# A change to a kernel

A Trainium2 kernel in Tile for eight cores. Each change is traced through the code before it is run; then its result is given, and at the end why.

## The inputs

From the reference program:

~~~python
D_MODEL = 1024
BATCH = 1
SEQ = 512
DEPTH = 2
GRID_W = 64
NA_HEADS = 8
NA_HEAD_DIM = 64
NA_WIDTH = NA_HEADS * NA_HEAD_DIM
NA_ROWS = 8
NA_COLS = 16
Q_BLOCK_COLS = 16
KEY_BAND_COLS = Q_BLOCK_COLS + NA_COLS
N_COL_BLOCKS = GRID_W // Q_BLOCK_COLS
F_GROUPS = 4
F_GROUP_DIM = 128
F_WIDTH = F_GROUPS * F_GROUP_DIM
IN_COLS = 3 * NA_WIDTH + F_WIDTH + 2 * D_MODEL
D_FF = 2816
RMS_EPS = 1e-6
kernel_name = "hybrid_na_fnet_macaron_encoder"
_drawn_inputs = setup_float32
def setup_float32(seed: int = 0) -> dict:
    key = jax.random.key(0)
    ks = jax.random.split(key, 20)
    L, D, F = DEPTH, D_MODEL, D_FF
    def w(k, shape, fan_in, mult=1.0):
        return jax.random.normal(k, shape, jnp.float32) * (mult * fan_in ** -0.5)
    def gain(k, shape):
        return 1.0 + 0.05 * jax.random.normal(k, shape, jnp.float32)
    return {
        "x": jax.random.normal(ks[0], (BATCH, SEQ, D), jnp.float32),
        "ffn1_norm": gain(ks[1], (L, D)),
        "ffn1_w_in": w(ks[2], (L, D, 2 * F), D),
        "ffn1_w_out": w(ks[3], (L, F, D), F),
        "mix_norm": gain(ks[4], (L, D)),
        "mix_w_in": w(ks[5], (L, D, IN_COLS), D),
        "mix_gate_bias": 0.1 * jax.random.normal(ks[6], (L, 2, D), jnp.float32),
        "na_rpb": 0.5 * jax.random.normal(ks[7], (L, NA_HEADS, 2 * NA_ROWS - 1, 2 * NA_COLS - 1), jnp.float32),
        "na_w_out": w(ks[8], (L, NA_WIDTH, D), NA_WIDTH),
        "f_w_out": w(ks[9], (L, F_WIDTH, D), F_WIDTH),
        "mix_w_o": w(ks[10], (L, D, D), D),
        "ffn2_norm": gain(ks[11], (L, D)),
        "ffn2_w_in": w(ks[12], (L, D, 2 * F), D),
        "ffn2_w_out": w(ks[13], (L, F, D), F),
        "final_norm": gain(ks[14], (D,)),
    }
def setup_float32(seed=0):
    import zlib
    import numpy as np
    out = dict(_drawn_inputs(seed))
    spreads = {}
    factors = {'mix_gate_bias': 2.792}
    for name, (base, spread) in spreads.items():
        noise = np.random.default_rng([zlib.crc32(name.encode()), seed]).standard_normal(out[name].shape)
        drawn = base * np.exp(spread * noise) if base else spread * noise
        out[name] = __import__('jax').numpy.asarray(drawn.astype(out[name].dtype))
    for name, factor in factors.items():
        out[name] = (out[name] * factor).astype(out[name].dtype)
    return out
def setup_inputs():
    return {k: jnp.asarray(v).astype(jnp.bfloat16) for k, v in setup_float32(0).items()}
~~~

## The kernel

This version passes the check below.

~~~python
import numpy as np
import ml_dtypes
from concourse import mybir
from concourse import bass
ALU = mybir.AluOpType
ACT = mybir.ActivationFunctionType
AX = mybir.AxisListType
BF = mybir.dt.bfloat16
F32 = mybir.dt.float32
F32R = mybir.dt.float32r
G8 = [list(range(8))]
NT, D, DFF, FS = 512, 1024, 2816, 352
EPS = 1e-6
def input_shard_spec():
    ax = ("core_a", "core_b", "hbm")
    col = (None, None, ax)
    return {
        "mix_norm": (None, ax),
        "ffn2_norm": (None, ax),
        "final_norm": (ax,),
        "mix_gate_bias": col,
        "na_rpb": (None, ax, None, None),
        "na_w_out": col,
        "f_w_out": col,
        "mix_w_o": col,
    }
def _consts():
    bf = ml_dtypes.bfloat16
    s = np.arange(NT)
    t = (s % 8) * 64 + s // 8
    ang = 2.0 * np.pi * ((t[:, None] * t[None, :]) % NT) / NT
    ct = (np.cos(ang) / np.sqrt(512.0)).reshape(4, 128, NT).transpose(1, 0, 2)
    st = (np.sin(ang) / np.sqrt(512.0)).reshape(4, 128, NT).transpose(1, 0, 2)
    dft = np.concatenate([ct, st], axis=1)
    e = np.arange(128)
    ad = 2.0 * np.pi * ((e[:, None] * e[None, :]) % 128) / 128
    cd = np.cos(ad) / np.sqrt(128.0)
    sd = -np.sin(ad) / np.sqrt(128.0)
    dd = np.stack([np.concatenate([cd[:, 0:64], sd[:, 0:64]], 1), np.concatenate([cd[:, 64:], sd[:, 64:]], 1)], 1)
    ident = np.eye(128)
    anti = np.eye(128)[::-1]
    mask = np.zeros((128, 3, 32, 8))
    for pi, off in enumerate((0, -8, -16)):
        j = (0, 1, 3)[pi]
        for p in range(128):
            q = 127 - p
            qcol = 16 * j + q // 8
            kcol = qcol - q // 8 + off + np.arange(32)
            ws = min(max(qcol - 8, 0), 48)
            ok = (kcol >= ws) & (kcol < ws + 16)
            mask[p, pi] = np.where(ok, 0.0, -1e30)[:, None]
    kperm = np.r_[8:24, 0:8, 24:32]
    mask[:, 1] = mask[:, 1][:, kperm]
    small = np.concatenate(
        [ident, anti, dd.reshape(128, 256), mask.reshape(128, 768)], axis=1
    )
    return dft.astype(bf), small.astype(bf), ident.astype(np.float32)
def kernel(tc, ins, outs):
    nc = tc.nc
    dft_np, small_np, _ = _consts()
    dft_d = nc.inline_tensor(dft_np, name="c_dft")
    small_d = nc.inline_tensor(small_np, name="c_small")
    from contextlib import ExitStack
    with ExitStack() as es:
        wp = es.enter_context(tc.sbuf_pool(name="wp", bufs=1))
        rp = es.enter_context(tc.sbuf_pool(name="rp", bufs=1))
        sp = es.enter_context(tc.sbuf_pool(name="sp", bufs=2))
        ps = es.enter_context(tc.psum_pool(name="ps", bufs=1))
        dp = es.enter_context(tc.tile_pool(name="dp", bufs=1, space=bass.MemoryType.DRAM))
        def mmtile(shape, dt=F32, name="mm"):
            return ps.tile(shape, dt, name=name, tag="mm", bufs=3)
        def wotile(shape, dt=F32, name="wo"):
            return ps.tile(shape, dt, name=name, tag="wo", bufs=4)
        rowg = wp.tile([8, 128], BF, name="rowg")
        identt = wp.tile([128, 128], BF, name="ident")
        from concourse.masks import make_identity
        make_identity(nc, identt[:])
        ident = identt[:]
        xins = [rp.tile([128, 2, D], BF, name=f"xin{h}", tag=f"yr{h}") for h in range(2)]
        xv = ins["x"][0].rearrange("(r i c) f -> i c r f", r=8, i=4, c=16)
        nc.sync.dma_start(out=xins[0][:, 0, 0:512], in_=xv[0][:, :, 0:512])
        nc.scalar.dma_start(out=xins[0][:, 1, 0:512], in_=xv[1][:, :, 0:512])
        nc.sync.dma_start(out=xins[0][:, 0, 512:1024], in_=xv[0][:, :, 512:1024])
        nc.scalar.dma_start(out=rowg[:], in_=ins["ffn1_norm"][0].rearrange("(k p) -> k p", p=128))
        nc.scalar.dma_start(out=xins[0][:, 1, 512:1024], in_=xv[1][:, :, 512:1024])
        pid = nc.sync.partition_id()
        win, wr, wo01, wo2 = {}, {}, {}, {}
        queue = []
        def pump(us, anchor):
            while queue and us > 0:
                cost, f, _ = queue.pop(0)
                d = f()
                us -= cost
                tc.add_manual_dep(d.ins, anchor.ins.name, mybir.DependencyInfo(mybir.DependencyClass.Sync, mybir.DependencyReason.DATA), reason="pace")
        def q(dst, src, cost=1.0):
            queue.append((cost, lambda: nc.sync.dma_start(out=dst, in_=src()), dst.tensor.name))
        def need(ap):
            left = [n for _, _, n in queue]
            assert ap.tensor.name not in left, (ap.tensor.name, left)
        def load_win(key, l):
            src = ins[f"{key}_w_in"][l].rearrange("(k p) (h f) -> p k h f", p=128, h=2)
            w = wp.tile([128, 8, 2 * FS], BF, name=f"win_{key}_{l}", tag="win", bufs=3)
            win[key, l] = w
            for kk in range(2):
                ks = slice(4 * kk, 4 * kk + 4)
                q(w[:, ks, 0:FS], lambda ks=ks: src[:, ks, 0, bass.ds(pid * FS, FS)], 1.08)
            if (key, l) == ("ffn1", 0):
                for kk in range(2):
                    ks = slice(4 * kk, 4 * kk + 4)
                    q(w[:, ks, FS : 2 * FS], lambda ks=ks: src[:, ks, 1, bass.ds(pid * FS, FS)], 1.08)
                return
            q(w[:, :, 448:704], lambda: src[:, :, 1, bass.ds(pid * FS, 256)], 1.5)
            q(w[:, :, 384:448], lambda: src[:, :, 1, bass.ds(pid * FS + 256, 64)], 0.73)
            q(w[:, :, 352:384], lambda: src[:, :, 1, bass.ds(pid * FS + 320, 32)], 0.36)
        def load_wr(key, l):
            t = wp.tile([128, 3, D], BF, name=f"wr_{key}_{l}", tag="wr", bufs=3)
            wr[key, l] = t
            src = ins[f"{key}_w_out"][l]
            for m in range(2):
                q(t[:, m, :], lambda m=m: src[bass.ds(pid * FS + 128 * m, 128), :], 0.73)
            q(t[0:96, 2, :], lambda: src[bass.ds(pid * FS + 256, 96), :], 0.55)
        def load_wc(key, l):
            so = ins[f"{key}_w_out"][l].rearrange("(r d) f -> d r f", r=8)
            a = wp.tile([128, 8, 2, 128], BF, name=f"wo01_{key}_{l}")
            b = wp.tile([96, 8, 128], BF, name=f"wo2_{key}_{l}")
            for m in range(2):
                q(a[:, :, m, :], lambda m=m: so[128 * m : 128 * m + 128][:, :, bass.ds(pid * 128, 128)], 1.46)
            q(b[:], lambda: so[256:352][:, :, bass.ds(pid * 128, 128)], 1.1)
            wo01[key, l], wo2[key, l] = a, b
        wvu, wqk, wg, naw, wf, wo = {}, {}, {}, {}, {}, {}
        dft = wp.tile([128, 8, NT], BF, name="dft")
        def load_mix(l):
            src = ins["mix_w_in"][l].rearrange("(k p) n -> p k n", p=128)
            vu = wp.tile([128, 8, 128], BF, name=f"wvu{l}")
            qk = wp.tile([128, 8, 128], BF, name=f"wqk{l}")
            g = wp.tile([128, 8, 2, 128], BF, name=f"wg{l}")
            for dst, off in ((qk[:, :, 0:64], 0), (qk[:, :, 64:128], 512), (vu[:, :, 0:64], 1024), (vu[:, :, 64:128], 1536)):
                q(dst, lambda off=off: src[:, :, off : off + 512][:, :, bass.ds(pid * 64, 64)], 0.73)
                if l == 0 and off > 0:
                    load_small2(off // 512 - 1)
            for s in range(2):
                q(g[:, :, s, :], lambda s=s: src[:, :, 2048 + 1024 * s : 3072 + 1024 * s][:, :, bass.ds(pid * 128, 128)], 1.46)
                if l == 0:
                    load_raw(0, 2 * s, 2 * s + 2)
            if l == 0:
                q(small[:], lambda: small_d[:, 128:1280], 0.9)
            f = wp.tile([128, 4, 128], BF, name=f"wf{l}")
            q(f[:], lambda: ins["f_w_out"][l].rearrange("(g e) f -> e g f", e=128), 0.73)
            na = wp.tile([128, 8, 128], BF, name=f"naw{l}")
            q(na[0:64], lambda: ins["na_w_out"][l].rearrange("(r d) f -> d r f", r=8), 0.73)
            if l == 0:
                load_raw(0, 4, 8)
            if l == 0:
                for s in range(4):
                    q(dft[:, 2 * s : 2 * s + 2, :], lambda s=s: dft_d[:, 2 * s : 2 * s + 2, :], 0.75)
            o = wp.tile([128, 8, 128], BF, name=f"wo{l}")
            q(o[:], lambda: ins["mix_w_o"][l].rearrange("(k p) f -> p k f", p=128), 1.46)
            wvu[l], wqk[l], wg[l], naw[l], wf[l], wo[l] = vu, qk, g, na, f, o
        biasm = {}
        gfb = wp.tile([128, 128], BF, name="gfb")
        cols = wp.tile([128, 9], F32, name="cols")
        colq = wp.tile([128, 9], F32, name="colq")
        hb = wp.tile([128, 4], F32, name="hb")
        identf = wp.tile([128, 128], F32, name="identf")
        small = wp.tile([128, 1152], BF, name="small")
        anti = small[:, 0:128]
        dd = small[:, 128:384].rearrange("p (h m) -> p h m", h=2)
        mask = small[:, 384:1152].rearrange("p (a c u) -> p a c u", a=3, u=8)
        rows = wp.tile([9, 128], BF, name="rows")
        raws = [rp.tile([128, 8, 48], BF, name=f"raw{l}") for l in range(2)]
        scr = dp.tile([1, 1024], BF, name="scr")
        xown = rp.tile([128, 4, 128], BF, name="xown", tag="ar02")
        def load_small():
            q(rows[0:2, :], lambda: ins["mix_norm"][:, :], 0.2)
            q(rows[2:4, :], lambda: ins["ffn2_norm"][:, :], 0.2)
            q(rows[4:8, :], lambda: ins["mix_gate_bias"].rearrange("l g f -> (l g) f"), 0.2)
            q(rows[8:9, :], lambda: ins["ffn1_norm"][1:2, bass.ds(pid * 128, 128)], 0.2)
        def load_small2(i):
            rflat = ins["na_rpb"].rearrange("l o a b -> o (l a b)")
            lo, n = ((16, 930), (0, 16), (946, 78))[i]
            q(scr[0:1, lo : lo + n], lambda: rflat[:, 0:n], 0.2)
        def load_raw(l, lo=0, hi=8):
            base = scr[0:1, :]
            for r in range(lo, hi):
                q(raws[l][r:128:8, :, :], lambda r=r: bass.AP(base.tensor, base.offset + l * 465 + r * 31, [[1, 16], [31, 8], [1, 48]]), 0.08)
        def prep_cols():
            need(rows[:])
            pcol = ps.tile([128, 9], BF, name="pcol", tag="st")
            nc.tensor.transpose(pcol[:], rows[:], ident[0:9, 0:9])
            nc.vector.tensor_copy(cols[:], pcol[:])
            nc.vector.tensor_scalar(out=hb[:], in0=cols[:, 4:8], scalar1=0.5, scalar2=None, op0=ALU.mult)
            nc.vector.tensor_scalar(out=colq[:, 0:2], in0=cols[:, 0:2], scalar1=0.5, scalar2=None, op0=ALU.mult)
            nc.vector.tensor_scalar(out=colq[:, 2:4], in0=cols[:, 2:4], scalar1=0.5, scalar2=None, op0=ALU.mult)
            nc.vector.tensor_scalar(out=colq[:, 8:9], in0=cols[:, 8:9], scalar1=0.5, scalar2=None, op0=ALU.mult)
        def prep_bias(l, pis=(0, 1, 2)):
            if 0 in pis:
                need(raws[l][:])
                need(small[:])
                biasm[l] = wp.tile([128, 3, 32, 8], BF, name=f"bm{l}")
            bm = biasm[l]
            for pi in pis:
                off = -8 * pi
                rv = raws[l][:, :, 16 + off : 48 + off].rearrange("p u k -> p k u")
                if pi == 1:
                    pieces = ((0, 16, rv[:, 8:24, :]), (16, 24, rv[:, 0:8, :]), (24, 32, rv[:, 24:32, :]))
                else:
                    pieces = ((0, 32, rv),)
                for lo, hi, v in pieces:
                    nc.vector.tensor_tensor(out=bm[:, pi, lo:hi, :], in0=v, in1=mask[:, pi, lo:hi, :], op=ALU.add)
        load_win("ffn1", 0)
        for _ in range(4):
            queue.pop(0)[1]()
        for i in (2, 3):
            nc.sync.dma_start(out=xins[1][:, i - 2, :], in_=xv[i])
        load_wr("ffn1", 0)
        for _ in range(3):
            queue.pop(0)[1]()
        xo = ins["x"][0].rearrange("(r i c) f -> i c r f", r=8, i=4, c=16)
        for i in range(4):
            q(xown[:, i, :], lambda i=i: xo[i][:, :, bass.ds(pid * 128, 128)], 0.4)
        load_small()
        for _ in range(8):
            queue.pop(0)[1]()
        load_mix(0)
        n0 = len(queue)
        load_win("ffn2", 0)
        load_wr("ffn2", 0)
        big = queue[n0:]
        del queue[n0:]
        load_raw(1)
        tiny = queue[n0:]
        del queue[n0:]
        wo_load = queue.pop()
        queue.append(big.pop(3))
        queue.append(tiny.pop(0))
        queue.append(wo_load)
        for i, e in enumerate(big):
            queue.append(e)
            if tiny:
                queue.append(tiny.pop(0))
        load_win("ffn1", 1)
        load_wr("ffn1", 1)
        load_mix(1)
        load_win("ffn2", 1)
        load_wc("ffn2", 1)
        q(gfb[:], lambda: ins["final_norm"][:].partition_broadcast(128), 0.3)
        onesc = wp.tile([128, 1], BF, name="onesc")
        nc.vector.memset(onesc[:], 1.0 / D)
        onesm = wp.tile([128, 128], F32R, name="onesm")
        nc.vector.memset(onesm[:].bitcast(F32), 1.0)
        mhalf = wp.tile([128, 2], F32, name="mhalf")
        nc.vector.memset(mhalf[:], -0.5)
        warm = wp.tile([128, 1], F32, name="warm")
        nc.scalar.activation(warm[:], onesc[:], ACT.Silu)
        class Rx:
            pass
        def rx_tiles():
            r = Rx()
            r.x = [rp.tile([128, 8, 256], BF, name=f"xr{h}", tag=f"xr{h}", bufs=2) for h in range(2)]
            r.s = [rp.tile([128, 8, 2], F32, name=f"sr{h}", tag=f"sr{h}", bufs=2) for h in range(2)]
            r.ss = [None, None]
            r.outs = [t[:] for t in r.x + r.s]
            return r
        def send(cc, sem, dst, src):
            inc = cc.remote_dma_broadcast_einops(dst, src, remote_sem=sem, repeat="R p f -> S p R f")
            cc.wait_inc(sem, inc, acquire=[dst])
        xT = wp.tile([128, NT], F32, name="xT")
        def xhalf(h):
            return xT[:, h * 256 : h * 256 + 256]
        def prescale(h, g):
            xg = sp.tile([128, 256], F32, name="xg")
            nc.scalar.activation(xg[:], xhalf(h), ACT.Copy, scale=cols[:, g : g + 1])
            return xg
        def emit_x(cc, sems, rx, h, g, po, xg, fac):
            np_ = len(sems) - 1
            w = 256 // np_
            for j in range(np_):
                js = slice(j * w, j * w + w)
                xs = sp.tile([128, w], BF, name="xs", tag="xs", bufs=3)
                nc.vector.scalar_tensor_tensor(out=xs[:], in0=po[j % len(po)][:, (j // len(po)) * w : (j // len(po)) * w + w], scalar=colq[:, g : g + 1], in1=xg[:, js], op0=ALU.mult, op1=ALU.add)
                send(cc, sems[j], rx.x[h][:, :, js], xs[:])
            xh = xhalf(h)
            pw_ = 256 // len(po)
            for j in range(len(po)):
                xj = xh[:, j * pw_ : j * pw_ + pw_]
                nc.vector.scalar_tensor_tensor(out=xj, in0=po[j][:, 0:pw_], scalar=fac, in1=xj, op0=ALU.mult, op1=ALU.add)
            sq = sp.tile([128, 256], BF, name="sq")
            nc.scalar.activation(sq[:], xh, ACT.Square)
            def stats():
                pst = ps.tile([128, 2], F32, name="pst", tag="st")
                for i in range(2):
                    nc.tensor.matmul(pst[:, i : i + 1], sq[:, i * 128 : i * 128 + 128], onesc[:], start=True, stop=True)
                sts = sp.tile([128, 2], F32, name="sts")
                nc.vector.tensor_scalar(out=sts[:], in0=pst[:], scalar1=EPS / 8, scalar2=None, op0=ALU.add)
                send(cc, sems[-1], rx.s[h][:], sts[:])
            return stats
        def rstd_cols(sview):
            ss = sp.tile([128, 2], F32, name="ss")
            nc.vector.tensor_reduce(out=ss[:], in_=sview.rearrange("p r i -> p i r"), axis=AX.X, op=ALU.add)
            return pow_cols(ss)
        def pow_cols(ss):
            rs = sp.tile([128, 2], F32, name="rs", bufs=4)
            nc.gpsimd.tensor_tensor(out=rs[:], in0=ss[:], in1=mhalf[:], op=ALU.pow)
            return rs
        def keep_warm(n):
            scratch = ps.tile([128, 256], F32, name="scratch", tag="st")
            for i in range(n):
                nc.tensor.matmul(scratch[:], ident, dft[:, i % 8, 0:256], start=True, stop=True)
            sink = sp.tile([128, 1], F32, name="sink")
            nc.vector.tensor_copy(sink[:], scratch[:, 0:1])
        class Rstd:
            def __init__(self, rx, h):
                self.rs = pow_cols(rx.ss[h]) if rx.ss[h] is not None else rstd_cols(rx.s[h][:])
                self.dg = sp.tile([128, 2, 128], F32R, name="dg")
                for i in range(2):
                    nc.vector.tensor_scalar(out=self.dg[:, i, :], in0=identf[:], scalar1=self.rs[:, i : i + 1], scalar2=None, op0=ALU.mult)
            def bcast(self):
                prb = ps.tile([128, 256], F32, name="prb", tag="st")
                nc.tensor.matmul(prb[:], onesm[:], self.dg[:].rearrange("p i f -> p (i f)"), start=True, stop=True)
                self.rb = sp.tile([128, 256], F32, name="rb", bufs=4)
                nc.scalar.copy(self.rb[:], prb[:])
        class Gated:
            def __init__(self, rx, w, h, bufs=6, packed=True):
                self.rx, self.w, self.h, self.pg, self.bufs = rx, w, h, {}, bufs
                self.R = None
                self.packed = packed
                self.od = (0, 2, 1) if packed else (0, 1, 2)
                self.a = [None] * 3
            def mm(self, m, s, t=0, nt=1):
                if m not in self.pg:
                    need(self.w[:])
                    self.pg[m] = mmtile([128, 384 if m == 2 and self.packed else 512], name="pg")
                pg, w, x = self.pg[m], self.w, self.rx.x[self.h]
                for k in range(8):
                    st, sp_ = k == 0, k == 7
                    if not self.packed:
                        M = 128 if m < 2 else 96
                        mm = nc.tensor.matmul(pg[0:M, 256 * s : 256 * s + 256], w[:, k, FS * s + m * 128 : FS * s + m * 128 + M], x[:, k, :], start=st, stop=sp_)
                    elif m < 2 or s == 0:
                        c = 256 if m == 2 else m * 128 + 448 * s
                        n = 256 // nt
                        mm = nc.tensor.matmul(pg[:, 256 * s + n * t : 256 * s + n * t + n], w[:, k, c : c + 128], x[:, k, n * t : n * t + n], start=st, stop=sp_)
                    else:
                        for t in range(2):
                            mm = nc.tensor.matmul(pg[64 * t : 64 * t + 64, 256:384], w[:, k, 384:448], x[:, k, 128 * t : 128 * t + 128], start=st, stop=sp_)
                return mm
            def evac(self, m):
                M = 128 if m < 2 else 96
                rb, pg = self.R.rb, self.pg[m]
                t12 = sp.tile([128, 2, 256], BF, name="t12")
                if m < 2 or not self.packed:
                    nc.vector.tensor_tensor(out=t12[0:M], in0=pg[0:M].rearrange("p (s t) -> p s t", s=2), in1=rb[0:M].unsqueeze(1).to_broadcast([M, 2, 256]), op=ALU.mult)
                else:
                    nc.vector.tensor_tensor(out=t12[0:96, 0, :], in0=pg[0:96, 0:256], in1=rb[0:96, :], op=ALU.mult)
                    nc.vector.tensor_tensor(out=t12[64:96, 1, :], in0=pg[96:128, 0:256], in1=rb[96:128, :], op=ALU.mult)
                    nc.vector.tensor_tensor(out=t12[0:64, 1, 0:128], in0=pg[0:64, 256:384], in1=rb[0:64, 0:128], op=ALU.mult)
                    nc.vector.tensor_tensor(out=t12[0:64, 1, 128:256], in0=pg[64:128, 256:384], in1=rb[64:128, 128:256], op=ALU.mult)
                sl = sp.tile([128, 256], BF, name="sl")
                nc.scalar.activation(sl[0:M], t12[0:M, 0, :], ACT.Silu)
                a = sp.tile([128, 256], BF, name="a", bufs=self.bufs)
                nc.vector.tensor_tensor(out=a[0:M], in0=sl[0:M], in1=t12[0:M, 1, :], op=ALU.mult)
                self.a[m] = a
        def wout_send(cc, sem, wrt, G, brt, hook=None):
            need(wrt[:])
            pw = [wotile([128, 2, 256], name="pw") for _ in range(4)]
            for n, m in enumerate(G.od):
                M = 128 if m < 2 else 96
                if n == 1 and hook is not None:
                    hook()
                for s8 in range(8):
                    mm = nc.tensor.matmul(pw[s8 // 2][:, s8 % 2, :], wrt[0:M, m, s8 * 128 : s8 * 128 + 128], G.a[m][0:M], start=(n == 0 and s8 % 2 == 0), stop=(n == 2), skip_group_check=True)
            bs = sp.tile([128, 8, 256], BF, name="bs")
            for b in range(4):
                if b % 2 == 1:
                    nc.scalar.copy(bs[:, 2 * b : 2 * b + 2, :], pw[b][:])
                else:
                    nc.vector.tensor_copy(bs[:, 2 * b : 2 * b + 2, :], pw[b][:])
            inc = cc.remote_dma_broadcast_einops(brt[:], bs[:], remote_sem=sem, rearrange="R p S f -> S p R f")
            cc.wait_inc(sem, inc, acquire=[brt[:]])
            return mm
        def preadd(brt):
            pre = sp.tile([128, 4, 256], BF, name="pre", bufs=1)
            nc.vector.tensor_tensor(out=pre[:], in0=brt[:, 0:4, :], in1=brt[:, 4:8, :], op=ALU.add)
            return pre
        def vsum(pre):
            s2 = sp.tile([128, 2, 256], BF, name="s2", bufs=1)
            nc.vector.tensor_tensor(out=s2[:], in0=pre[:, 0:2, :], in1=pre[:, 2:4, :], op=ALU.add)
            s1 = sp.tile([128, 256], F32, name="s1", bufs=1)
            nc.vector.tensor_tensor(out=s1[:], in0=s2[:, 0, :], in1=s2[:, 1, :], op=ALU.add)
            return s1
        def presum(pre, np_=1, alloc=wotile):
            w = 256 // np_
            po = [alloc([128, w], name="po") for j in range(np_)]
            for j in range(np_):
                for r in range(4):
                    nc.tensor.matmul(po[j][:], ident, pre[:, r, j * w : j * w + w], start=(r == 0), stop=(r == 3))
            return po
        def ffn_head(key, l, rx, pb=(2.2, 1.1), split=1):
            G0 = Gated(rx, win[key, l], 0)
            def s0():
                G0.R = Rstd(rx, 0)
                for t in range(split):
                    G0.mm(0, 0, t, split)
                    mm = G0.mm(0, 1, t, split)
                pump(pb[0], mm)
            def s1():
                G0.mm(G0.od[1], 0)
                G0.R.bcast()
            def s2():
                G0.evac(0)
                G0.mm(G0.od[1], 1)
            def s3():
                G0.evac(G0.od[1])
                G0.mm(G0.od[2], 0)
                mm = G0.mm(G0.od[2], 1)
                G0.evac(G0.od[2])
                pump(pb[1], mm)
            return G0, [s0, s1, s2, s3]
        def ffn_rs(key, l, rx, head, g, nxt, pb=(2.2, 1.1), mid=None, split=1):
            G0, stages = head
            for st in stages:
                st()
            wrt = wr[key, l]
            nrx = rx_tiles()
            br = [rp.tile([128, 8, 256], BF, name=f"br{h}", tag=f"fr{h}") for h in range(2)]
            with tc.collective(replica_groups=G8, sems=7, shared_outs=[t[:] for t in br] + nrx.outs) as cc:
                mm = wout_send(cc, cc.sems[0], wrt, G0, br[0])
                if mid is not None:
                    mid()
                xg = prescale(0, g)
                G1 = Gated(rx, win[key, l], 1, packed=(key, l) != ("ffn1", 0))
                G1.R = Rstd(rx, 1)
                G1.mm(0, 0)
                mm = G1.mm(0, 1)
                pump(pb[0], mm)
                _, mb, mc = G1.od
                G1.mm(mb, 0)
                G1.R.bcast()
                pre = preadd(br[0])
                G1.evac(0)
                G1.mm(mb, 1)
                po = presum(pre)
                ws = emit_x(cc, cc.sems[2:4], nrx, 0, g, po, xg, 0.5)
                G1.evac(mb)
                G1.mm(mc, 0)
                mm = G1.mm(mc, 1)
                G1.evac(mc)
                pump(pb[1], mm)
                wout_send(cc, cc.sems[1], wrt, G1, br[1], ws)
                xg = prescale(1, g)
                H = nxt(nrx)
                st = H[1]
                st[0]()
                st[1]()
                pre = preadd(br[1])
                st[2]()
                po = presum(pre, split)
                stats = emit_x(cc, cc.sems[4 : 5 + split], nrx, 1, g, po, xg, 0.5)
                st[3]()
                for f in st[4:5]:
                    f()
                stats()
                for f in st[5:]:
                    f()
                H[1][:] = []
            return nrx, H
        ARTAG = (("fr0", "fr1", "ar02"), ("yr0", "yr1", "ar12"))
        def ffn_last(key, l, rx, head):
            w, a01, a2 = win[key, l], wo01[key, l], wo2[key, l]
            ar = [[rp.tile([128 if m < 2 else 96, 8, 256], BF, name=f"ar{h}{m}", tag=ARTAG[h][m]) for m in range(3)] for h in range(2)]
            pieces = ((0, (0,)), (0, (1,)), (1, (0,)), (1, (1,)))
            wst = [rp.tile([128, 8, len(ii)], F32, name=f"wst{n}") for n, (_, ii) in enumerate(pieces)]
            wide = [rp.tile([128, 8, 128], BF, name=f"wide{n}", tag=("xr0", "xr1", "or1", "wide3")[n], bufs=(2, 2, 1, 1)[n]) for n in range(4)]
            with tc.collective(replica_groups=G8, sems=14, shared_outs=[t[:] for hh in ar for t in hh] + [t[:] for t in wide + wst]) as cc:
                for h in range(2):
                    G0 = head[0] if h == 0 else Gated(rx, w, h)
                    def fin(m):
                        G0.evac(m)
                        M = 128 if m < 2 else 96
                        send(cc, cc.sems[h * 3 + m], ar[h][m][:], G0.a[m][0:M])
                    if h == 1:
                        G0.R = R1
                        G0.mm(0, 0)
                        mm = G0.mm(0, 1)
                        pump(1.2, mm)
                    if h == 1:
                        G0.R.bcast()
                    _, mb, mc = G0.od
                    G0.mm(mb, 0)
                    if h == 0:
                        G0.R.bcast()
                    fin(0)
                    if h == 0:
                        R1 = Rstd(rx, 1)
                    G0.mm(mb, 1)
                    fin(mb)
                    G0.mm(mc, 0)
                    mm = G0.mm(mc, 1)
                    fin(mc)
                    pump(1.2, mm)
                xtok = rp.tile([128, 4, 128], F32, name="xtok", tag="or0")
                pxt = mmtile([128, 4, 128], name="pxt")
                for i in range(4):
                    nc.tensor.transpose(pxt[:, i, :], xT[:, i * 128 : i * 128 + 128], identf[:])
                nc.scalar.copy(xtok[:], pxt[:])
                rs = [None] * 4
                def piece(n, prev=None):
                    h, ii = pieces[n]
                    ni = len(ii)
                    po = mmtile([128, ni, 128], name="pot")
                    for i in ii:
                        for m in (0, 2, 1):
                            for r in range(8):
                                wt = a01[:, r, m, :] if m < 2 else a2[:, r, :]
                                nc.tensor.matmul(po[:, i - ii[0], :], ar[h][m][:, r, i * 128 : i * 128 + 128], wt, start=(m == 0 and r == 0), stop=(m == 1 and r == 7))
                    xn = sp.tile([128, ni, 128], F32, name="xn")
                    q0 = 2 * h + ii[0]
                    nc.vector.scalar_tensor_tensor(out=xn[:], in0=po[:], scalar=0.5, in1=xtok[:, q0 : q0 + ni, :], op0=ALU.mult, op1=ALU.add)
                    pay = sp.tile([128, ni, 128], BF, name="pay")
                    pss = sp.tile([128, ni], F32, name="pss")
                    junk = sp.tile([128, 128], F32, name="junk")
                    for i in range(ni):
                        nc.scalar.activation(junk[:], xn[:, i, :], ACT.Square, scale=1.0 / 32.0, accum_out=pss[:, i : i + 1])
                    nc.vector.tensor_tensor(out=pay[:], in0=xn[:], in1=gfb[:].unsqueeze(1).to_broadcast([128, ni, 128]), op=ALU.mult)
                    if prev is not None:
                        rstd_piece(prev)
                    pst = sp.tile([128, ni], F32, name="sts")
                    nc.vector.tensor_scalar(out=pst[:], in0=pss[:], scalar1=EPS / 8, scalar2=None, op0=ALU.add)
                    def sends():
                        send(cc, cc.sems[10 + n], wst[n][:], pst[:])
                        send(cc, cc.sems[6 + n], wide[n][:], pay[:].rearrange("p i f -> p (i f)"))
                    return sends
                def rstd_piece(n):
                    ni = len(pieces[n][1])
                    ss = sp.tile([128, ni], F32, name="ss")
                    nc.vector.tensor_reduce(out=ss[:], in_=wst[n][:].rearrange("p r i -> p i r"), axis=AX.X, op=ALU.add)
                    rs[n] = sp.tile([128, ni], F32, name="rs", bufs=4)
                    nc.gpsimd.tensor_tensor(out=rs[n][:], in0=ss[:], in1=mhalf[:, 0:ni], op=ALU.pow)
                def out_q(n, i):
                    final(2 * pieces[n][0] + pieces[n][1][i], wide[n][:, :, i * 128 : i * 128 + 128], rs[n][:, i : i + 1])
                piece(0)()
                piece(1, 0)()
                out_q(0, 0)
                piece(2, 1)()
                piece(3, 2)()
                out_q(1, 0)
                out_q(2, 0)
                rstd_piece(3)
                out_q(3, 0)
        def final(q4, src, rcol):
            ov = outs[0][0].rearrange("(r i c) f -> i c r f", r=8, i=4, c=16)
            o = sp.tile([128, 8, 128], BF, name="o", tag="o" if q4 < 2 else "bs")
            nc.vector.tensor_scalar(out=o[:, 0:6], in0=src[:, 0:6], scalar1=rcol, scalar2=None, op0=ALU.mult)
            nc.scalar.activation(o[:, 6:8], src[:, 6:8], ACT.Copy, scale=rcol)
            nc.sync.dma_start(out=ov[q4], in_=o[:].rearrange("p r f -> p (r f)"))
        KB = (0, 64, 192, 256)
        PAT = (0, 1, 1, 2)
        class Mix:
            pass
        def mix_proj(l, rx, M, h):
            xh = rx.x[h]
            hs = slice(h * 256, h * 256 + 256)
            box = {}
            def s0():
                need(wqk[l][:])
                need(wvu[l][:])
                box["R"] = R = Rstd(rx, h)
                M.rs[h] = R.rs
                pqk = box["pqk"] = mmtile([128, 256], name="pqk")
                pvu = box["pvu"] = mmtile([128, 2, 128], name="pvu")
                nt = 2 if h == 1 else 1
                n = 256 // nt
                for t in range(nt):
                    for k in range(8):
                        mm = nc.tensor.matmul(pqk[:, n * t : n * t + n], wqk[l][:, k, :], xh[:, k, n * t : n * t + n], start=(k == 0), stop=(k == 7))
                    if h == 1 and t == 0 and l == 1:
                        pump(4.4, mm)
                    for i in range(t * 2 // nt, (t + 1) * 2 // nt):
                        for k in range(8):
                            mm = nc.tensor.matmul(pvu[:, i, :], xh[:, k, i * 128 : i * 128 + 128], wvu[l][:, k, :], start=(k == 0), stop=(k == 7))
                if h == 0:
                    pump(1.0 if l else 0.8, mm)
            def s1():
                pass
            def s2():
                need(wg[l][:])
                pg = box["pg"] = mmtile([128, 2, 256], name="pga")
                if h == 1:
                    box["R"].bcast()
                for k in range(8):
                    nc.tensor.matmul(pg[:, 0, :], wg[l][:, k, 0, :], xh[:, k, :], start=(k == 0), stop=(k == 7))
                if h == 0:
                    box["R"].bcast()
            def gmm1(lo=0, hi=8):
                for k in range(lo, hi):
                    nc.tensor.matmul(box["pg"][:, 1, :], wg[l][:, k, 1, :], xh[:, k, :], start=(k == 0), stop=(k == 7))
            def s3():
                rb, rs, pqk, pvu = box["R"].rb, box["R"].rs, box["pqk"], box["pvu"]
                if h == 0:
                    gmm1()
                nc.vector.scalar_tensor_tensor(out=M.qT[:, hs], in0=pqk[0:64, :], scalar=0.125, in1=rb[0:64, :], op0=ALU.mult, op1=ALU.mult)
                nc.vector.tensor_tensor(out=M.kT[:, hs], in0=pqk[64:128, :], in1=rb[64:128, :], op=ALU.mult)
                for i in range(2):
                    nc.scalar.activation(M.vu[:, 2 * h + i, :], pvu[:, i, :], ACT.Copy, scale=rs[:, i : i + 1])
            def gates():
                rb, pg = box["R"].rb, box["pg"]
                zg = sp.tile([128, 2, 256], BF, name="zg", bufs=1)
                nc.vector.tensor_tensor(out=zg[:], in0=pg[:], in1=rb[:].unsqueeze(1).to_broadcast([128, 2, 256]), op=ALU.mult)
                for s in range(2):
                    nc.scalar.activation(M.thg[h][:, s, :], zg[:, s, :], ACT.Tanh, scale=0.5, bias=hb[:, 2 * l + s : 2 * l + s + 1])
            return [s0, s1, s2, s3], gates, gmm1
        def mix_head(l, rx):
            M = Mix()
            M.vu = sp.tile([128, 4, 128], BF, name="vu", bufs=1)
            M.vx = sp.tile([128, 2, 64], BF, name="vx", bufs=1)
            M.qT = sp.tile([64, NT], BF, name="qT", bufs=1)
            M.kT = sp.tile([64, NT], BF, name="kT", bufs=1)
            M.thg = [sp.tile([128, 2, 256], BF, name=f"thg{h}", bufs=1) for h in range(2)]
            M.rs = [None, None]
            M.pS = [None, None]
            st, gates, _ = mix_proj(l, rx, M, 0)
            M.gates0 = gates
            M.G = wp.tile([128, 8, 128], BF, name=f"G{l}")
            def g_mm():
                need(wf[l][:])
                for hf in range(2):
                    pG = wotile([128, 4, 128], name="pG")
                    for r4 in range(4):
                        r = hf * 4 + r4
                        nc.tensor.matmul(pG[:, r4, :], dd[:, r % 2, :], wf[l][:, r // 2, :], start=True, stop=True)
                    nc.scalar.copy(M.G[:, hf * 4 : hf * 4 + 4, :], pG[:])
            def filler():
                for h in range(2):
                    M.pS[h] = wotile([128, 2, 256], name="pS")
                    for jl in range(2):
                        j = 2 * h + jl
                        mm = nc.tensor.matmul(M.pS[h][:, jl, :], anti, biasm[l][:, PAT[j], :, :].rearrange("p c u -> p (c u)"), start=(jl == 0), stop=False, skip_group_check=True)
                        if j == 0 and l == 0:
                            pump(5.2, mm)
            def filler2():
                gates()
                need(naw[l][:])
                nc.vector.tensor_copy(naw[l][64:128], naw[l][0:64])
                nc.scalar.activation(warm[:], onesc[:], ACT.Exp)
            s2 = st[2]
            def s2g():
                s2()
                g_mm()
                if l == 0:
                    prep_bias(0, (0, 1))
            s3 = st[3]
            def s3b():
                if l == 0:
                    prep_bias(0, (2,))
                s3()
            st[2], st[3] = s2g, s3b
            st.append(filler)
            st.append(filler2)
            return M, st
        def mixer(l, rx, head, g, nxt):
            M, st = head
            for s in st:
                s()
            vu, vx, qT, kT, thg, G = M.vu, M.vx, M.qT, M.kT, M.thg, M.G
            fr = [rp.tile([128, 8, 256], BF, name=f"fr{h}", tag=f"fr{h}") for h in range(2)]
            orr = [rp.tile([128, 8, 128], BF, name=f"or{h}", tag=f"or{h}") for h in range(2)]
            yr = [rp.tile([128, 8, 256], BF, name=f"yr{h}", tag=f"yr{h}") for h in range(2)]
            nrx = rx_tiles()
            with tc.collective(replica_groups=G8, sems=13, shared_outs=[t[:] for t in fr + orr + yr] + nrx.outs) as cc:
                st1, gates1, gmm1 = mix_proj(l, rx, M, 1)
                pS = M.pS
                for s in st1:
                    s()
                for dst, src in ((vx[0:64, 0, :], vu[64:128, 0, 0:64]), (vx[64:128, 0, :], vu[0:64, 2, 0:64]), (vx[0:64, 1, :], vu[64:128, 1, 0:64]), (vx[64:128, 1, :], vu[0:64, 3, 0:64])):
                    nc.vector.tensor_copy(dst, src)
                def scores(h):
                    for jl in range(2):
                        j = 2 * h + jl
                        qj = qT[:, j * 128 : j * 128 + 128]
                        kj = kT[:, KB[j] : KB[j] + 256]
                        if j in (0, 3):
                            nc.tensor.matmul(pS[h][:, jl, :], qj, kj, start=False, stop=True, skip_group_check=True)
                        else:
                            nc.tensor.matmul(pS[h][:, jl, 0:128], qj, kj[:, 64:192], start=False, stop=False, skip_group_check=True)
                            nc.tensor.matmul(pS[h][:, jl, 128:256].rearrange("p (a b) -> p a b", a=2), qj, kj.rearrange("p (a b) -> p a b", b=64)[:, 0:4:3, :], start=False, stop=True, skip_group_check=True)
                scores(0)
                scores(1)
                need(dft[:])
                pf = wotile([128, NT], name="pf")
                for i in range(4):
                    for s in range(2):
                        mm = nc.tensor.matmul(pf[64 * s : 64 * s + 64, :], vu[:, i, 64:128], dft[:, 4 * s + i, :], start=(i == 0), stop=(i == 3))
                gmm1(0, 5)
                nmx, P, rsum, Pn = [None, None], [None, None], [None, None], [None, None]
                fs = [sp.tile([128, 256], BF, name="fs") for _ in range(2)]
                def exps(h):
                    P[h] = sp.tile([128, 2, 256], BF, name="P")
                    rsum[h] = sp.tile([128, 2], F32, name="rsum")
                    for jl in range(2):
                        nc.scalar.activation(P[h][:, jl, :], pS[h][:, jl, :], ACT.Exp, bias=nmx[h][:, jl : jl + 1], accum_out=rsum[h][:, jl : jl + 1])
                for h in range(2):
                    nmx[h] = sp.tile([128, 2], F32, name="nmx")
                    nc.vector.tensor_reduce(out=nmx[h][:], in_=pS[h][:], axis=AX.X, op=ALU.max, negate=True)
                    if h == 0:
                        exps(0)
                    else:
                        for i in range(2):
                            if i == 0:
                                nc.vector.tensor_copy(fs[i][:], pf[:, 256 * i : 256 * i + 256])
                            else:
                                nc.scalar.copy(fs[i][:], pf[:, 256 * i : 256 * i + 256])
                            send(cc, cc.sems[i], fr[i][:], fs[i][:])
                exps(1)
                vt = [[vu[:, 0, 0:64], vu[:, 1, 0:64]], [vu[:, 1, 0:64], vx[:, 0, :]], [vu[:, 2, 0:64], vx[:, 1, :]], [vu[:, 2, 0:64], vu[:, 3, 0:64]]]
                PT = [None, None]
                def norm_T(h):
                    rinv = sp.tile([128, 2], F32, name="rinv")
                    nc.vector.reciprocal(rinv[:], rsum[h][:])
                    Pn = sp.tile([128, 2, 256], BF, name="Pn")
                    for jl in range(2):
                        nc.vector.tensor_scalar(out=Pn[:, jl, :], in0=P[h][:, jl, :], scalar1=rinv[:, jl : jl + 1], scalar2=None, op0=ALU.mult)
                    pT = wotile([128, 2, 2, 128], BF, name="pT")
                    for jl in range(2):
                        for c in range(2):
                            nc.tensor.transpose(pT[:, jl, c, :], Pn[:, jl, c * 128 : c * 128 + 128], ident)
                    PT[h] = sp.tile([128, 2, 2, 128], BF, name="PT")
                    nc.vector.tensor_copy(PT[h][:], pT[:])
                def pv(h):
                    poo = wotile([128, 128], name="poo")
                    for c in range(2):
                        for jl in range(2):
                            mm = nc.tensor.matmul(poo[64 * jl : 64 * jl + 64, :], vt[2 * h + jl][c], PT[h][:, jl, c, :], start=(c == 0), stop=(c == 1))
                    os_ = sp.tile([128, 128], BF, name="os")
                    if h == 1 and l == 0:
                        pump(0.4, mm)
                    nc.scalar.copy(os_[:], poo[:])
                    send(cc, cc.sems[2 + h], orr[h][:], os_[:])
                y1 = [None, None]
                def yf(h, part):
                    if part == 0:
                        pyf[h] = mmtile([128, 256], name="pyf")
                    for r in range(4 * part, 4 * part + 4):
                        nc.tensor.matmul(pyf[h][:], G[:, r, :], fr[h][:, r, :], start=(r == 0), stop=(r == 7))
                    if part == 1 and h == 0:
                        yf_out(h)
                def yf_out(h):
                    y1[h] = sp.tile([128, 256], BF, name="y1")
                    nc.vector.scalar_tensor_tensor(out=y1[h][:], in0=thg[h][:, 1, :], scalar=1.0, in1=pyf[h][:], op0=ALU.add, op1=ALU.mult)
                def ya(h):
                    pya = [wotile([128, 128], name=f"pya{jl}") for jl in range(2)]
                    for r in range(8):
                        for jl in range(2):
                            nc.tensor.matmul(pya[jl][:], naw[l][64 * jl : 64 * jl + 64, r, :], orr[h][64 * jl : 64 * jl + 64, r, :], start=(r == 0), stop=(r == 7))
                    y2 = sp.tile([128, 256], BF, name="y2")
                    y = sp.tile([128, 256], BF, name="y")
                    for jl in range(2):
                        js = slice(jl * 128, jl * 128 + 128)
                        nc.vector.scalar_tensor_tensor(out=y2[:, js], in0=thg[h][:, 0, js], scalar=1.0, in1=pya[jl][:], op0=ALU.add, op1=ALU.mult)
                        nc.vector.tensor_tensor(out=y[:, js], in0=y1[h][:, js], in1=y2[:, js], op=ALU.add)
                        send(cc, cc.sems[4 + 2 * h + jl], yr[h][:, :, js], y[:, js])
                norm_T(0)
                gmm1(5, 8)
                pv(0)
                pyf = [None, None]
                yf(0, 0)
                norm_T(1)
                yf(0, 1)
                pv(1)
                gates1()
                xg = [prescale(h, g) for h in range(2)]
                nc.scalar.activation(warm[:], onesc[:], ACT.Silu)
                yf(1, 0)
                ya(0)
                yf(1, 1)
                yf_out(1)
                ya(1)
                keep_warm(6)
                for h in range(2):
                    need(wo[l][:])
                    pw = [wotile([128, 128 if h == 0 else 256], name="pwo") for _ in range(2 - h)]
                    w = 128
                    for j in range(256 // w):
                        for r in range(8):
                            mm = nc.tensor.matmul(pw[j][:] if h == 0 else pw[0][:, j * w : j * w + w], wo[l][:, r, :], yr[h][:, r, j * w : j * w + w], start=(r == 0), stop=(r == 7))
                    if h == 1:
                        stats()
                    stats = emit_x(cc, (cc.sems[8:11] if h == 0 else cc.sems[11:13]), nrx, h, g, pw, xg[h], 0.5)
                pump(3.3, mm)
                H = nxt(nrx)
                H[1].pop(0)()
                stats()
            return nrx, H
        ET = mybir.EngineType
        es.enter_context(tc.manual_schedule(engines={ET.PE, ET.Activation, ET.DVE, ET.Pool}))
        rx = rx_tiles()
        gc = wp.tile([128, 8], F32, name="gc")
        nc.vector.tensor_copy(identf[:], ident)
        pgc = ps.tile([128, 8], BF, name="pgc", tag="st")
        def x_in(h):
            pts = []
            for kk in range(4):
                pt = wotile([128, 2, 256], BF, name="pt")
                for k2 in range(2):
                    for i in range(2):
                        nc.tensor.transpose(pt[:, k2, i * 128 : i * 128 + 128], xins[h][:, i, (2 * kk + k2) * 128 : (2 * kk + k2) * 128 + 128], ident)
                pts.append(pt)
                if h == 0 and kk == 0:
                    nc.tensor.transpose(pgc[:], rowg[:], ident[0:8, 0:8])
                    nc.vector.tensor_copy(gc[:], pgc[:])
                for k2 in range(2):
                    k = 2 * kk + k2
                    if kk % 2 == 0:
                        nc.vector.tensor_scalar(out=rx.x[h][:, k, :], in0=pt[:, k2, :], scalar1=gc[:, k : k + 1], scalar2=None, op0=ALU.mult)
                    else:
                        nc.scalar.activation(rx.x[h][:, k, :], pt[:, k2, :], ACT.Copy, scale=gc[:, k : k + 1])
        def x_sq(h):
            ss = sp.tile([128, 2], F32, name="ss0")
            junk = sp.tile([128, D], BF, name="junk0", tag="bs")
            nc.scalar.activation(junk[:], xins[h][:, 0, :], ACT.Square, scale=1.0 / 32.0, accum_out=ss[:, 0:1])
            junk = sp.tile([128, D], BF, name="junk1", tag="bs")
            nc.vector.scalar_tensor_tensor(out=junk[:], in0=xins[h][:, 1, :], scalar=1.0 / D, in1=xins[h][:, 1, :], op0=ALU.mult, op1=ALU.mult, accum_out=ss[:, 1:2])
            se = sp.tile([128, 2], F32, name="se0")
            nc.vector.tensor_scalar(out=se[:], in0=ss[:], scalar1=EPS, scalar2=None, op0=ALU.add)
            rx.ss[h] = se
        def x_own():
            need(xown[:])
            px = wotile([128, 4, 128], BF, name="px")
            for i in range(4):
                nc.tensor.transpose(px[:, i, :], xown[:, i, :], ident)
            nc.scalar.copy(xT[:], px[:].rearrange("p i f -> p (i f)"))
        x_in(0)
        x_sq(0)
        G0 = Gated(rx, win["ffn1", 0], 0, packed=False)
        G0.R = Rstd(rx, 0)
        G0.mm(0, 0)
        mm = G0.mm(1, 0)
        pump(2.9, mm)
        G0.mm(0, 1)
        G0.R.bcast()
        G0.evac(0)
        mm = G0.mm(1, 1)
        G0.evac(1)
        pump(2.9, mm)
        x_in(1)
        G0.mm(2, 0)
        mm = G0.mm(2, 1)
        G0.evac(2)
        x_sq(1)
        rx, H = ffn_rs("ffn1", 0, rx, (G0, []), 0, lambda r: mix_head(0, r), pb=(4.0, 0.6), mid=lambda: (x_own(), prep_cols()), split=2)
        rx, H = mixer(0, rx, H, 2, lambda r: ffn_head("ffn2", 0, r, split=2))
        rx, H = ffn_rs("ffn2", 0, rx, H, 8, lambda r: ffn_head("ffn1", 1, r))
        prep_bias(1)
        rx, H = ffn_rs("ffn1", 1, rx, H, 1, lambda r: mix_head(1, r), split=2)
        rx, H = mixer(1, rx, H, 3, lambda r: ffn_head("ffn2", 1, r, split=2))
        ffn_last("ffn2", 1, rx, H)
~~~

## The check

Each version is built for the chip and then run in the instruction-level simulator with its race detector on. The run must end, and the outputs must be finite and agree with the reference within bounds. A version can fail by a data race, a semaphore race, a deadlock, NaN or inf, wrong values, a read of memory that it has not written, or a refusal by the build. The simulator fills memory that was never written with NaN and refuses most reads of bytes that still belong to an earlier tile. Tile gives a tile its slot at its first write; tiles of one tag take their slots in the order in which the code first writes them, while other ready work may be reordered; a deadlock over slots is found when the kernel is built.

## Change 1, to the kernel above

~~~diff
--- before.py
+++ after.py
@@ -800,8 +800,12 @@
             pts = []
             for kk in range(4):
                 pt = wotile([128, 2, 256], BF, name="pt")
-                for k2 in range(2):
-                    for i in range(2):
+                for k2, i in ((0, 0), (1, 0), (0, 1), (1, 1)):
+                    if h == 0 and kk == 0 and k2 == 0 and i == 1:
+                        warm_up(2)
+                        zsink = sp.tile([128, 1], F32, name="zsink", bufs=1)
+                        nc.vector.tensor_copy(zsink[:], pz[:, 0:1])
+                    if True:
                         nc.tensor.transpose(pt[:, k2, i * 128 : i * 128 + 128], xins[h][:, i, (2 * kk + k2) * 128 : (2 * kk + k2) * 128 + 128], ident)
                 pts.append(pt)
                 if h == 0 and kk == 0:
@@ -828,6 +832,13 @@
             for i in range(4):
                 nc.tensor.transpose(px[:, i, :], xown[:, i, :], ident)
             nc.scalar.copy(xT[:], px[:].rearrange("p i f -> p (i f)"))
+        wz = sp.tile([128, 256], BF, name="wz", bufs=1)
+        nc.vector.memset(wz[:], 0.0)
+        pz = mmtile([128, 256], name="pz")
+        def warm_up(n):
+            for _ in range(n):
+                nc.tensor.matmul(pz[:], wz[:, 0:128], wz[:], start=True, stop=True)
+        warm_up(9)
         x_in(0)
         x_sq(0)
         G0 = Gated(rx, win["ffn1", 0], 0, packed=False)
~~~

### Trace

1. Hunk by hunk.
 - Hunk 1 (`x_in`): the nested `k2`, `i` loops become one loop over `((0, 0), (1, 0), (0, 1), (1, 1))`. For `h == 0, kk == 0`, before `(0, 1)`, it adds `warm_up(2)`, a tile `zsink` ([128,1] F32, `sp`, bufs=1) and a DVE copy of `pz[:, 0:1]`. It touches `pt` (tag "wo"), `pz` (tag "mm") and `zsink`.
 - Hunk 2: adds `wz` ([128,256] BF, `sp`, bufs=1), a DVE memset of it, `pz = mmtile([128, 256], name="pz")`, the function `warm_up`, and the call `warm_up(9)` before `x_in(0)`. It touches `wz` and one slot of tag "mm". No semaphore is written by hand and no collective is altered.

2. Does the new loop still fill every part of `pt`? The destination is `pt[:, k2, i * 128 : i * 128 + 128]`. The four trips write (0, 0:128), (1, 0:128), (0, 128:256) and (1, 128:256). That is all 512 columns, each once, as before. The source `xins[h][:, i, (2 * kk + k2) * 128 : ...]` uses the same two indices. For kk=0 the columns are 0:128 and 128:256; for kk=2, 512:640 and 640:768; for kk=3, 768:896 and 896:1024. The set of pairs is unchanged and only the order differs, so no value moves.

3. Could the order matter through PSUM state? The Trainium skill's PSUM page says that a transpose of 2-byte elements never accumulates, that it overwrites whatever its flag, and that it clears only bits, not data. Each run here is 128 bf16 elements at unit step, starting at byte 0, 256, 512 or 768. Those are 4-byte boundaries with even length, so each element lands at its own address. Swapping the middle two transposes leaves the same data.

4. Are the guard and the names sound? `if h == 0 and kk == 0 and k2 == 0 and i == 1` is true on one trip, the third of the first `kk` of `x_in(0)`; on `x_in(1)` it is never true. `warm_up` and `pz` are named inside `x_in`, whose `def` comes first, but both are bound in `kernel` before `x_in(0)` is called, so the closure finds them. `if True:` always runs the transpose. The later `for k2 in range(2)` rebinds `k2` for the scaling and does not depend on the earlier value.

5. Who writes `wz` before it is read? `nc.vector.memset(wz[:], 0.0)` covers all 128 partitions and 256 columns. The matmul reads `wz[:, 0:128]` as stationary and `wz[:]` as moving, both inside those bytes. The reader is PE and the writer DVE, so the tracked read-after-write on `wz` gives a semaphore wait. Nothing writes `wz` again, and bufs=1 with a single tile of the tag leaves no reuse. The read is closed by the memset line.

6. Are the operands legal? Stationary is [128,128] bf16, moving is [128,256] bf16, and the output is [128,256] fp32, 1024 bytes, inside one 2 KiB bank. `start=True, stop=True` on each makes every matmul a whole group, so the eleven products overwrite with 0. K is 128 on both sides. The copy reads PSUM fp32 on DVE and writes SBUF fp32, which is allowed. The values are 0, so no NaN appears, and `zsink` feeds nothing.

7. Is there a write/read conflict on the bank of `pz`? Nine matmuls write it, then two more, then DVE reads column 0. The matmuls are on one queue; the PSUM page says that they start and complete in program order, so the writes land in order. The copy depends on the last two through `pz`, so DVE waits for PE. While DVE reads, PE may run the transposes of trips three and four, but these write `pt`, a "wo" slot, and two live tiles do not share a bank. No pair is left unordered.

8. Can the extra "mm" tile starve the pool? Bufs is 3. First writes in code order: `pz` at `warm_up(9)`, then `pg` for m=0 (`G0.mm(0, 0)`), `pg` for m=1 (`G0.mm(1, 0)`), then `pg` for m=2 (`G0.mm(2, 0)`). The first three take the three slots. The fourth takes the slot of `pz`, free after the `zsink` copy. That copy is early on DVE, inside `x_in(0)`; it needs only `warm_up(2)`, which precedes `G0.mm(2, 0)` on PE by far. A middle trip: the next "mm" tile, `pg` m=0 of G1, needs `pg` m=0 of G0 freed by `G0.evac(0)`, or any slot then free, as before. Later tiles only shift by one slot, and `pz` is dead by then, so their waits are unchanged in kind.

9. Do the fixed orders of PE and DVE form a cycle? Under `manual_schedule`, DVE runs the `identf` copy, the `wz` memset, the `zsink` copy, the `pgc` copy, then the scalings. PE runs nine matmuls, two transposes, two matmuls, two transposes, then the `pgc` transpose. The `wz` memset needs nothing from PE. The first two transposes need the `xins[0][:, 0, 0:512]` DMA and `ident`; neither comes from a DVE instruction after the `zsink` copy. The `zsink` copy needs PE up to the two matmuls, which need no DVE work beyond the memset. The chain runs forward only.

10. Is there room? PSUM: mm 3, wo 4, st 1 makes 8 banks, and `pz` uses an existing slot, so nothing is added. SBUF: `wz` adds 512 bytes per partition and `zsink` a padded few. Summing the tiles by pool gives about 105 KB for `wp`, 49 KB for `rp` and 52 KB for `sp`, about 206,000 bytes against the about 208 KiB usable. The margin is about 7 KB against about 0.5 KB of growth.

11. Does the added PE work disturb later neighbours? `x_sq`, `Rstd` and the pump anchors keep their lines. The pump edges hang on later matmuls `mm` (the first two on those returned by `G0.mm`), not on the warm-up products. The `pgc` tile (tag "st") stays first of its tag, since `pz` uses "mm".

12. Weighing: no fault was found. The riskiest new access is the DVE read of `pz[:, 0:1]` from a bank PE is writing, with the slot later passed to `pg`. It is closed by its tracked dependence on `warm_up(2)` and by the slot of `pz` being free for `G0.mm(2, 0)` only after this copy. The outputs should keep the same values, so the forecast is a pass.

Verdict before the run: it passes the check (chance of passing: 95 in 100).

### Result

The version passed the check.

## Why change 1 passed

A near version deadlocked:

~~~text
concourse.bass_interp.DeadlockException: Deadlock detected!
Tile pgc_190 (needed by I-210, InstMatmult from kernel.py::810) is waiting for a slot of tag 'st' of pool 'ps' (bufs=1); all of that tag's slots are held by pz_193.
If the tiles on a line above must be live at the same time, raise bufs= for their tag or give some of them another tag.
Core 0, ins I-211, InstTensorCopy from kernel.py::811 deadlocked waiting for instruction I-210, InstMatmult from kernel.py::810 to complete in instruction I-211
Core 0, ins I-212, InstTensorScalarPtr from kernel.py::815 deadlocked waiting for instruction I-211, InstTensorCopy from kernel.py::811 to complete in instruction I-212
[cut]
~~~

From that version to this one:

~~~diff
--- before.py
+++ after.py
@@ -804,4 +804,6 @@
                     if h == 0 and kk == 0 and k2 == 0 and i == 1:
                         warm_up(2)
+                        zsink = sp.tile([128, 1], F32, name="zsink", bufs=1)
+                        nc.vector.tensor_copy(zsink[:], pz[:, 0:1])
                     if True:
                         nc.tensor.transpose(pt[:, k2, i * 128 : i * 128 + 128], xins[h][:, i, (2 * kk + k2) * 128 : (2 * kk + k2) * 128 + 128], ident)
@@ -833,5 +835,5 @@
         wz = sp.tile([128, 256], BF, name="wz", bufs=1)
         nc.vector.memset(wz[:], 0.0)
-        pz = ps.tile([128, 256], F32, name="pz", tag="st")
+        pz = mmtile([128, 256], name="pz")
         def warm_up(n):
             for _ in range(n):
@@ -839,6 +841,4 @@
         warm_up(9)
         x_in(0)
-        zsink = sp.tile([128, 1], F32, name="zsink", bufs=1)
-        nc.vector.tensor_copy(zsink[:], pz[:, 0:1])
         x_sq(0)
         G0 = Gated(rx, win["ffn1", 0], 0, packed=False)
~~~

The change could most easily have broken over PSUM slots. Tag `"st"` of pool `ps` has one slot, and `x_in(0)` needs it for `pgc` at `nc.tensor.transpose(pgc[:], rowg[:], ident[0:8, 0:8])`.

The near version put `pz` in that tag, wrote it first in `warm_up(9)`, and read it last in a `zsink` copy after `x_in(0)`. The message says that `pgc_190`, needed by I-210, waits while `pz_193` holds the slot. I-211, the copy into `gc`, waits for I-210, and I-212 waits for I-211. DVE keeps its program order under `manual_schedule`, so the `zsink` copy that would free `pz` sits behind them. That last link is read from the code; the printed message is cut.

Here `pz = mmtile([128, 256], name="pz")` takes one of three `"mm"` slots and leaves `"st"` to `pgc`. The copy also stands before the `pgc` transpose. The fourth `"mm"` tile, `pg` for m=2, is first written long after that copy, so the slot is free. By the code either edit alone breaks the cycle; neither alone was run. The deciding rule, that a slot is held until its tile's last access, shows in the message together with the fixed engine order in the code.

The trace in hindsight. The forecast was right. Steps 8, 9 and 11 decided it: `pz` uses a spare `"mm"` slot, the DVE and PE orders run forward, and `pgc` stays first in `"st"`. They did not name the one-slot tag as the danger.

Step 12 is false in "from a bank PE is writing": the last PE write to `pz` is `warm_up(2)`, which the copy waits for, and PE writes that slot again no earlier than `G0.mm(2, 0)`, as step 7 and step 8 imply.

Two recounts hold: eleven warm-up matmuls and 3 + 4 + 1 = 8 banks. Step 10 is low on SBUF: the tiles of `wp` come to about 107,000 bytes, not 105 KB, so with about 49,000 for `rp` and 52,000 for `sp` the sum is about 208,000 bytes and the margin about 5,000, not 7 KB. The growth of about 0.5 KB still fits. The pass settles the slot and space doubts in the build; it says nothing of bank timing on a chip.

To carry over. When a warm-up tile is added under a fixed engine order to a tag with one slot, check that its last access stands, on its own engine, before any instruction that depends on the next tile of the same tag. A tag with one slot leaves no slack.
